# A change to a kernel

A Trainium2 kernel in raw Bass. Each change is traced through the code before it is run; then its result is given, and at the end why.

## The inputs

From the reference program:

~~~python
D_MODEL = 1024
BATCH = 1
SEQ = 1024
DEPTH = 1
DEC_BATCH = 1
DEC_SEQ = 32
PAST_LEN = 1024
CHUNK = 64
HA = 8
DKA = 128
DVA = 128
CONV_W = 4
QK_A = HA * DKA
VA = HA * DVA
C_CONV = 2 * QK_A + VA
HB = 8
DHB = 64
WB = HB * DHB
BAND_CHUNKS = 8
BAND_PAST = BAND_CHUNKS * CHUNK
REL_MIN = -(CHUNK - 1)
REL_MAX = 128
N_REL = REL_MAX - REL_MIN + 1
O_Z = C_CONV
O_B = O_Z + VA
O_A = O_B + HA
O_QKV_B = O_A + HA
O_GATE = O_QKV_B + 3 * WB
N_IN = O_GATE + 2 * D_MODEL
N_GROUPS = 4
EXP_PER_GROUP = 4
N_EXPERTS = N_GROUPS * EXP_PER_GROUP
D_EXPERT = 256
TOP_K = 2
ALPHA = (2 * DEPTH) ** 0.25
BETA_INIT = (8 * DEPTH) ** -0.25
LN_EPS = 1e-5
RMS_EPS = 1e-6
kernel_name = 'hybrid_streaming_encoder_step'
~~~

The reference program's inputs, by name, type and shape:

~~~text
x_prompt: float32 [1, 1024, 1024]
x_sample: float32 [1, 32, 1024]
c_prompt: float32 [1, 1024]
c_sample: float32 [1, 1024]
state_conv_a: float32 [1, 1, 3, 3072]
state_gdn: float32 [1, 1, 8, 128, 128]
cache_k_b: float32 [1, 1, 512, 8, 64]
cache_v_b: float32 [1, 1, 512, 8, 64]
ln_in_g: float32 [1024]
ln_in_b: float32 [1024]
w_mod: float32 [1, 1024, 6144]
b_mod: float32 [1, 6144]
w_in: float32 [1, 1024, 7696]
conv_w: float32 [1, 4, 3072]
a_log: float32 [1, 8]
dt_bias: float32 [1, 8]
gdn_norm_w: float32 [1, 128]
rel_bias: float32 [1, 8, 192]
w_up_a: float32 [1, 1024, 1024]
w_up_b: float32 [1, 512, 1024]
w_out: float32 [1, 1024, 1024]
ln1_g: float32 [1, 1024]
ln1_b: float32 [1, 1024]
w_rg: float32 [1, 1024, 4]
b_rg: float32 [1, 4]
w_re: float32 [1, 1024, 16]
b_re: float32 [1, 16]
w_gate_e: float32 [1, 16, 1024, 256]
w_up_e: float32 [1, 16, 1024, 256]
w_down_e: float32 [1, 16, 256, 1024]
ln2_g: float32 [1, 1024]
ln2_b: float32 [1, 1024]
~~~

## The kernel

This version passes the check below. Parts that the changes do not touch are left out, as marked.

~~~python
from contextlib import ExitStack
import numpy as np
import concourse.bass as bass
from concourse import mybir
F32 = mybir.dt.float32
F32R = mybir.dt.float32r
ALU = mybir.AluOpType
ACT = mybir.ActivationFunctionType
AX = mybir.AxisListType
P = 128
D = 1024
KD = D // P
PR = 1024
SR = 32
ROWS = PR + SR
TILES = PR // P + 1
PAD = TILES * P
NJ = 3
NW = ROWS // NJ
# ... lines 20 to 28 left out
DHB = 64
PAIRS = HB // 2
# ... lines 31 to 37 left out
MAXCH = 32
TCH = MAXCH + 4
RING = 4
TAB_E, TAB_S, TAB_END, TAB_N = 0, TCH, 2 * TCH, 2 * TCH + NE
# ... lines 42 to 53 left out
    def __init__(self, eng, sem, base=0):
        self.eng, self.sem, self.base, self.n = eng, sem, base, 0
# ... lines 56 to 63 left out
def flat2(ap):
    return ap.rearrange("p a b -> p (a b)")
# ... lines 66 to 69 left out
    def h(self, k, lo, hi):
        return [m[:, k, lo:hi] for m in self.hT]
# ... lines 72 to 85 left out
def sb(nc, ctx, name, shape, dtype=F32):
    return ctx.enter_context(nc.sbuf_tensor(name, shape, dtype))
def plain(ap):
    return ap.bitcast(F32)
def split_matmul(pe, out, lhsT, rhs, start, stop):
    (lh, ll), (rh, rl) = lhsT, rhs
    pe.matmul(out, lh, rh, start=start, stop=False)
    pe.matmul(out, lh, rl, start=False, stop=False)
    return pe.matmul(out, ll, rh, start=False, stop=stop)
# ... lines 95 to 100 left out
def phase_entry(nc, c):
# ... lines 102 to 104 left out
    LANE = P // GROUPS
    WM = 3
    BA = 2 * HA
# ... lines 108 to 110 left out
    with ExitStack() as ctx:
# ... lines 112 to 123 left out
        wba2 = [sb(nc, ctx, f"wba_{n}", [P, KD, BA], F32R) for n in ("high", "low")]
# ... lines 125 to 130 left out
        psm = ctx.enter_context(nc.psum_tensor("psm", [P, HALF], F32))
# ... lines 132 to 134 left out
        w_in = [c.sem(f"m_w{i}") for i in range(WM)]
# ... lines 136 to 138 left out
        c_in, id_in, small, lanes_zero, silu_done, nega_done, m_step, m_taken, b_ready, b_taken = (
            c.sem("n_" + n) for n in ("cin", "idin", "small", "lanes", "silu", "nega", "mstep", "mtaken", "bready", "btaken"))
# ... lines 141 to 143 left out
        dchain, eps_set, ba_T, g_raw, g_high, g_split = (
            c.sem("n_" + n) for n in ("chain", "eps", "baT", "graw", "ghigh", "gsplit"))
# ... lines 146 to 206 left out
                def high(w):
                    act.wait_ge(g_raw, 16 * (w + 1))
                    act.activation(c.w2[w][0][:, :, :], c.wraw[:, :, :], ACT.Copy).then_inc(g_high, 1)
# ... lines 210 to 239 left out
                def modulation(k):
                    pe.wait_ge(w_in[k % WM], 16 * (k // WM + 1))
                    for j in range(GROUPS):
                        mm = pe.matmul(psm[j * LANE:(j + 1) * LANE, :], lanes[:, k, :], wm[k % WM][:, j, :],
                                       start=(k == 0), stop=(k == KD - 1))
                    mm.then_inc(m_step, 1)
# ... lines 246 to 333 left out
def phase_deltanet(nc, c):
    d = c.d
    G3 = 3
    NGRP = TILES // G3
# ... lines 338 to 343 left out
    QB, KB, VB, ZB = range(4)
# ... lines 345 to 354 left out
    c.ahead = NEXT % 2
# ... lines 356 to 369 left out
        lo, hi = min(per * n, total), min(per * (n + 1), total)
# ... lines 371 to 378 left out
    use, count = {}, [0] * NGRP
# ... lines 380 to 389 left out
    with ExitStack() as ctx:
        def buf(name, shape):
            return sb(nc, ctx, name, shape)
        wraw, w2 = c.wraw, c.w2
# ... lines 394 to 403 left out
        HALVES = (slice(0, HB2), slice(HB2, P))
# ... lines 405 to 426 left out
        bank = [ctx.enter_context(nc.psum_tensor(f"bk{i}", [P, 512], F32)) for i in range(8)]
# ... lines 428 to 463 left out
        with nc.Block() as block:
# ... lines 465 to 469 left out
                def weights(w):
                    if w > EARLY:
                        weights_split(sp, w - 1)
                    head, b = jobs[w] if w < NEXT else (HA + 1, VB)
                    sp.dma_start(wraw[:, :, :], d["w_gdn"][head, b] if head < HA else d["w_att"][head - HA, b]).then_inc(s["w_raw"], 16)
# ... lines 475 to 513 left out
                def high(w):
                    if w > NEXT:
                        return
                    act.wait_ge(s["w_raw"], 16 * (w - EARLY + 1))
                    if w >= 2:
                        act.wait_ge(s["pj_ready"], NJ * (w - 1))
                    act.activation(w2[w % 2][0][:, :, :], wraw[:, :, :], ACT.Copy).then_inc(s["w_high"], 1)
# ... lines 521 to 687 left out
                def low(w):
                    if w > NEXT:
                        return
                    pool.wait_ge(s["w_high"], w - EARLY + 1)
                    hi, lo = w2[w % 2]
                    pool.tensor_tensor(lo[:, :, :], wraw[:, :, :], plain(hi[:, :, :]), ALU.subtract).then_inc(s["w_split"], 1)
# ... lines 694 to 713 left out
            def _(pe):
# ... lines 715 to 762 left out
                def norms(a):
                    pe.wait_ge(s["sq"], a + 1)
                    pe.wait_ge(free[1], use[a, "SQ", 1])
                    for t in range(TILES):
                        for rows in HALVES:
                            mm = pe.matmul(stg[1][rows, t:t + 1], tl(sqq, t)[:, rows], c.consts[:, C_ONE, 0:1], start=True, stop=True)
# ... lines 769 to 832 left out
                for i, m in enumerate((C_CUM, C_BLK, C_CH0, C_CH1)):
                    mm = pe.matmul(stg[0][:, i * TILES * HA:(i + 1) * TILES * HA], c.consts[:, m, :],
# ... lines 835 to 879 left out
            def _(dve):
# ... lines 881 to 910 left out
                def low(w):
                    dve.wait_ge(s["w_high"], w - EARLY + 1)
                    hi, lo = w2[w % 2]
                    dve.tensor_tensor(lo[:, :, :], wraw[:, :, :], plain(hi[:, :, :]), ALU.subtract).then_inc(s["w_split_v"], 1)
# ... lines 915 to 993 left out
                def second(h, a, name):
# ... lines 995 to 1048 left out
                    if name == "T_O":
                        dve.wait_ge(s["pj_taken"], 2 + NJ * (jobs.index((h, ZB)) + 1))
                        for g in range(NGRP):
                            src = take_from(dve, h, "T_O", g)
                            lo, hi = g * W3, min((g + 1) * W3, ROWS)
# ... lines 1054 to 1127 left out
def phase_attention(nc, c):
# ... lines 1129 to 1134 left out
    with ExitStack() as ctx:
        def buf(name, shape, dtype=F32):
            return sb(nc, ctx, name, shape, dtype)
        w = [buf(f"wa{i}", [P, KD, P]) for i in range(2)] + [c.wraw]
        w2 = [c.w2[1 - c.ahead], [buf(f"wa1_{n}", [P, KD, P], F32R) for n in ("high", "low")], c.w2[c.ahead]]
        qT = [c.raw[0], buf("qT1", [P, PAD])]
        kT = [c.raw[1], buf("kT1", [P, ROWS])]
        vT = c.raw[2]
# ... lines 1143 to 1148 left out
        yb = [buf(f"yb{i}", [P, ROWS]) for i in range(2)]
# ... lines 1150 to 1152 left out
        spare = [buf(f"spare{i}", [P, D]) for i in range(4)]
        sc = [ctx.enter_context(nc.psum_tensor(f"sc{i}", [P, 1024], F32)) for i in range(2)]
        pst = ctx.enter_context(nc.psum_tensor("pst", [P, 1024], F32))
        psy = ctx.enter_context(nc.psum_tensor("psy", [P, 512], F32))
        pj = ctx.enter_context(nc.psum_tensor("pja", [P, 512], F32))
# ... lines 1158 to 1167 stand in the diff
        def keys(t):
            if t == TILES - 1:
                return 0, KT, NKS
            first = max(0, t - KT + 1)
# ... lines 1172 to 1174 left out
        def unit(p, t, e):
            return 2 * (TILES * p + t) + e + 1
# ... lines 1177 to 1180 left out
        def job(p, o, j):
            return 3 * NJ * (p - 1) + NJ * o + j + 1
        with nc.Block() as block:
            @block.sync
            def _(sp):
                def weights(p):
                    for o, b in enumerate(ORDER):
                        if p == 1 and o == 0:
                            continue
                        if p > 1 and split(p - 1, o) > 0:
                            sp.wait_ge(s["w_split"], split(p - 1, o))
                        sp.dma_start(w[b][:, :, :], d["w_att"][p, b]).then_inc(s[f"w{b}"], 16)
# ... lines 1193 to 1199 left out
                        sp.wait_ge(s["y_ready"], tile(p - 1, TILES - 1))
                    sp.dma_start(kc[:, :], d["k_cache"][p]).then_inc(s["k_in"], 16)
                    sp.dma_start(vc[:, :, :], d["v_cache"][p]).then_inc(s["v_in"], 16)
                def outputs(p):
# ... lines 1204 to 1207 left out
                    sp.dma_start(d["kb_p"][p], kT[i][:, PR - BAND:PR]).then_inc(s["kv_out"], 16)
                    sp.dma_start(d["kb_s"][p], kT[i][:, PR:ROWS]).then_inc(s["kv_out"], 16)
# ... lines 1210 to 1212 left out
                def modulation(i):
                    m, k, half = 1 + i // (2 * KD), i // 2 % KD, i % 2
                    if i >= RM:
                        sp.wait_ge(s["m_step"], (i - RM) // 2 + 1)
                    sp.dma_start(ring[i % RM].rearrange("p (n c) -> p n c", n=2),
                                 d["w_mod"][4 * m + 2 * half:4 * m + 2 * half + 2, :, k, :].rearrange("n p c -> p n c")).then_inc(wm_in[i % RM], 16)
                def gate_rows(m):
                    out = d["gate_rows"].rearrange("(g s k) c -> g s (k c)", g=4, s=2)
                    sp.wait_ge(s["m_taken"], 2 * m)
                    for g, sec in enumerate(ROW_SECTIONS):
                        for n in (2 * sec, 2 * sec + 1):
                            if n // 4 == m:
                                lo = n % 4 * 32
                                sp.dma_start(out[g][:, n % 2 * 512:n % 2 * 512 + 512], mod[lo:lo + 2, m - 1, :]).then_inc(s["rows_out"], 16)
                rows = d["b_mod"].rearrange("(m j c) -> j m c", m=3, j=4)
                sp.wait_ge(s["bm_zero"], 1)
                for j in range(4):
                    sp.dma_start(mod[32 * j:32 * j + 2, :, :], rows[j, 1:3].unsqueeze(0).to_broadcast([2, 2, 512])).then_inc(s["bm_in"], 16)
                sp.wait_ge(c.toep, 16 * HB)
                tables(0)
                weights(1)
                cache(0)
                for p in range(PAIRS):
                    if p == PAIRS - 1:
                        sp.wait_ge(s["sc_ready"], tile(p - 1, TILES - 1))
                        modulation(len(early))
                        sp.wait_ge(s["kv_out"], 64 * p)
# ... lines 1240 to 1248 stand in the diff
                        sp.wait_ge(s["w_split"], split(PAIRS - 1, 2))
                        sp.dma_start(c.wraw[:, :, :], d["w_gates"][0, 0]).then_inc(s["g_in"], 16)
                        for i in range(len(early)):
                            modulation(i)
                    if p + 2 < PAIRS:
                        weights(p + 2)
                    if p + 1 < PAIRS:
                        cache(p + 1)
                    else:
                        for i in range(RM, 2 * MSTEPS):
                            modulation(i)
                        for m in (1, 2):
                            gate_rows(m)
                    sp.wait_ge(s["y_taken"], tile(p, TILES - 1))
# ... lines 1263 to 1267 left out
            def _(act):
                def high(p, o):
                    b = ORDER[o]
                    if p == 1 and o == 0:
                        return
                    act.wait_ge(s[f"w{b}"], 16 * (p if o > 0 else p - 1))
                    if p > 1:
                        act.wait_ge(s["pj_ready"], job(p - 1, o, NJ - 1))
                    act.activation(w2[b][0][:, :, :], w[b][:, :, :], ACT.Copy).then_inc(s["w_high"], 1)
                def take(p, o, j):
                    act.wait_ge(s["pj_ready"], job(p, o, j))
# ... lines 1279 to 1287 left out
                def take_v(p, j):
                    act.wait_ge(s["vt_ready"], NJ * p + j + 1)
                    if p >= 2:
                        act.wait_ge(s["y_ready"], tile(p - 2, TILES - 1))
# ... lines 1292 to 1299 left out
                def soft(p, t, e):
                    nk = keys(t)[2]
                    act.wait_ge(s["x_ready"], unit(p, t, e))
                    if tile(p, t) > 2:
                        act.wait_ge(s["pt_ready"], unit(p, t, e) - 4)
                    act.activation(pr[tile(p, t) % 2][e][:, 0:nk], x[e][:, 0:nk], ACT.Exp, scale=SCALE, bias=num[:, e, 1:2],
                                   accum_out=num[:, e, 2:3]).then_inc(s["p_ready"], 1)
                def turned(p, t, e):
                    n = keys(t)[1]
                    act.wait_ge(s["pt_ready"], unit(p, t, e))
                    if t > 0 or p > 0:
                        act.wait_ge(s["y_ready"], tile(p, t) - 1)
# ... lines 1312 to 1315 left out
                        a = act.activation(pt[e][:, 0:BAND], pst[:, 0:BAND], ACT.Copy)
                    a.then_inc(s["pt_taken"], 1)
                for j in range(NJ):
                    take_v(0, j)
# ... lines 1320 to 1329 stand in the diff
                            soft(p, i, 0)
                            soft(p, i, 1)
                        if 1 <= i <= TILES:
                            turned(p, i - 1, 0)
                            turned(p, i - 1, 1)
                        if p + 1 < PAIRS and i < TILES:
# ... lines 1336 to 1341 stand in the diff
            @block.tensor
            def _(pe):
                def product(p, o, j, out):
                    b = ORDER[o]
                    if j == 0 and (p > 1 or o > 0):
                        pe.wait_ge(s["w_split"], split(p, o))
                    n = job(p, o, j)
                    if n > 1:
                        pe.wait_ge(s["pj_taken"], n - 1)
                    for k in range(KD):
                        mm = split_matmul(pe, out[:, 0:NW], [m[:, k, :] for m in w2[b]],
                                          c.h(k, j * NW, (j + 1) * NW), start=(k == 0), stop=(k == KD - 1))
                        if k == KD - 1:
                            mm.then_inc(s["pj_ready"], 1)
                        yield
                def products(p):
                    for o in range(3):
                        for j in range(NJ):
                            yield from product(p, o, j, pj)
                def turn_v(p, j):
                    if j == 0 and p > 0:
                        pe.wait_ge(s["pj_taken"], job(p, 0, NJ - 1))
# ... lines 1364 to 1369 left out
                    tr.then_inc(s["vt_ready"], 1)
                def scores(p, t):
                    if t == 0 and p == 0:
                        pe.wait_ge(s["qz"], 1)
# ... lines 1374 to 1381 left out
                    for a, b in cuts:
                        for e in range(2):
                            lo, hi = e * DHB, e * DHB + DHB
# ... lines 1385 to 1388 left out
                            mm = pe.matmul(sc[e][:, a:b], qT[p % 2][lo:hi, t * P:(t + 1) * P], rhs, start=True, stop=True)
# ... lines 1390 to 1399 left out
                def values(p, t, vjobs):
                    first, n, _ = keys(t)
                    pe.wait_ge(s["pt_taken"], unit(p, t, 1))
                    if t > 0 or p > 0:
                        pe.wait_ge(s["y_taken"], tile(p, t) - 1)
# ... lines 1405 to 1407 left out
                    for k in range(n):
                        m = SR if t == TILES - 1 and k == n - 1 else P
                        for e in range(2):
# ... lines 1411 to 1415 left out
                            mm = pe.matmul(psy[cols, 0:P], lhsT, pt[e][0:m, k * P:(k + 1) * P],
                                           start=(k == 0), stop=(k == n - 1))
                    mm.then_inc(s["y_ready"], 1)
                for j in range(NJ):
                    turn_v(0, j)
                def modulation():
                    pe.wait_ge(s["pj_taken"], job(PAIRS - 1, 2, NJ - 1))
                    for i in range(MSTEPS):
                        k = i % KD
                        for half in range(2):
                            n = 2 * i + half
                            pe.wait_ge(wm_in[n % RM], 16 * (n // RM + 1))
                        if i == KD:
                            pe.wait_ge(s["m_taken"], 2)
                        for j in range(4):
                            mm = pe.matmul(pj[32 * j:32 * j + 32, :], c.sc[:, k, :],
# ... lines 1432 to 1437 stand in the diff
                        for _ in range(n):
                            next(fill, None)
                    for i in range(TILES + 2):
                        if i < TILES:
                            scores(p, i)
                        vjob = p + 1 < PAIRS and NJ <= i < 2 * NJ
                        if vjob:
                            pe.wait_ge(s["y_taken"], tile(p, i - 3))
                            turn_v(p + 1, i - NJ)
                        last = p == PAIRS - 1
                        step(0 if last else FILL)
# ... lines 1449 to 1460 stand in the diff
                dve.memset(mod[:, :, :], 0.0).then_inc(s["bm_zero"], 1)
                dve.memset(qT[0][:, ROWS:PAD], 0.0)
                dve.memset(qT[1][:, ROWS:PAD], 0.0).then_inc(s["qz"], 1)
                def soft(st, p, t, e):
                    nk, b0 = keys(t)[2], bcol(t)
                    if unit(p, t, e) > 2:
                        dve.wait_ge(s["p_ready"], unit(p, t, e) - 2)
                    dve.wait_ge(s["sc_ready"], tile(p, t))
                    dve.memset(waits[:, :], 0.0)
                    st.link(dve.tensor_tensor_reduce(x[e][:, 0:nk], sc[e][:, 0:nk], bias[:, e, b0:b0 + nk],
                                                     1.0, -3.0e38, ALU.add, ALU.max, num[:, e, 0:1]))
                    dve.tensor_scalar(num[:, e, 1:2], num[:, e, 0:1], -SCALE, None, ALU.mult).then_inc(s["x_ready"], 1)
                def norm(st, p, t, e):
                    nk = keys(t)[2]
                    dve.wait_ge(s["p_ready"], unit(p, t, e))
# ... lines 1476 to 1478 left out
                def out(p, t):
                    r = rows_of(t)
                    dve.wait_ge(s["y_ready"], tile(p, t))
                    if p >= 2 and t == 0:
                        dve.wait_ge(s["yb_out"], 16 * (p - 1))
                    dve.tensor_copy(yb[p % 2][:, t * P:t * P + r], psy[:, 0:r]).then_inc(s["y_taken"], 1)
                def take_mod(m):
                    if m == 0:
                        dve.wait_ge(s["bm_in"], 64)
                    dve.wait_ge(s["m_step"], KD * (m + 1))
                    for h in range(2):
                        lo, sec = 64 * h, 2 * (m + 1) + h
                        dve.scalar_tensor_tensor(out=mod[lo:lo + 64, m, :], in0=pj[lo:lo + 64, :], scalar=1.0 if sec in (2, 4, 5) else 0.0,
                                                 in1=mod[lo:lo + 64, m, :], op0=ALU.add, op1=ALU.add).then_inc(s["m_taken"], 1)
                def low(p, o):
                    b = ORDER[o]
                    dve.wait_ge(s["w_high"], split(p, o))
                    if p > 1:
                        dve.wait_ge(s["pj_ready"], job(p - 1, o, NJ - 1))
                    dve.tensor_tensor(w2[b][1][:, :, :], w[b][:, :, :], plain(w2[b][0][:, :, :]),
                                      ALU.subtract).then_inc(s["w_split"], 1)
                for p in range(PAIRS):
                    st = Chain(dve, s["chain"], PER * p)
# ... lines 1502 to 1506 left out
                        st.mark(dve.memset(bias[CH:P, e, 0:CH], -1e30))
                        st.mark(dve.memset(bias[0:CH, e, W - CH:W], -1e30))
                    st.wait()
# ... lines 1510 to 1520 stand in the diff
                            norm(st, p, i, 0)
                            norm(st, p, i, 1)
                        if i >= 2:
                            out(p, i - 2)
                        if p == 0 and i in (0, 1):
                            low(1, i + 1)
                        if p + 2 < PAIRS and i in (NJ, 2 * NJ, 3 * NJ):
                            low(p + 2, i // NJ - 1)
# ... lines 1529 to 1531 left out
def phase_merge(nc, c):
    d = c.d
    RAW_Y, RG, RU = 2, 4, 4
    GATES = 2 * KD
    JOBS = GATES + 2 * KD
    B0, A0 = GATES, GATES + KD
    NY = PAIRS + HA
    def depth(j):
        return PAIRS if B0 <= j < A0 else KD
    with ExitStack() as ctx:
        raw = [c.wraw, sb(nc, ctx, "wx1", [P, KD, P])]
        w2 = [c.w2[c.ahead], c.w2[1 - c.ahead]]
# ... lines 1544 to 1549 stand in the diff
        w_in = [[c.sem(f"x_w{i}{h}") for h in range(2)] for i in range(2)]
        y_in = [c.sem(f"x_y{i}") for i in range(RAW_Y)]
        w_high, w_split, y_high, y_split, g_ready, g_taken, u_ready, u_taken, mixed = (c.sem("x_" + n) for n in (
            "whigh", "wsplit", "yhigh", "ysplit", "g", "gtaken", "u", "utaken", "mixed"))
        def source(j):
            if j < B0:
                return d["w_gates"][j // 2, j % 2]
            return d["w_up_b"][j - B0] if j < A0 else d["w_up_a"][j - A0]
        def half(j, h):
            return slice(h * depth(j) // 2, (h + 1) * depth(j) // 2)
        def y_parts(i):
            return [m[:, i, :] for m in yb2] if i < PAIRS else [m[:, i - PAIRS, :] for m in c.hT]
        def cols(n):
            return slice(n * NW, (n + 1) * NW)
        def y_after(j):
            if 2 <= j < 2 + PAIRS:
                return [j - 2]
            if B0 <= j < A0:
                return [PAIRS + j - B0]
            return []
        with nc.Block() as block:
# ... lines 1571 to 1578 stand in the diff
                    if i >= RAW_Y:
# ... lines 1580 to 1590 stand in the diff
                sp.wait_ge(u_ready, NJ * KD)
                for k in range(0, KD, 2):
                    sp.dma_start(c.wo[:, k:k + 2, :], d["w_out"][:, k:k + 2, :]).then_inc(c.wo_in, 16)
            @block.gpsimd
            def _(pool):
                c.retire(pool)
            @block.tensor
            def _(pe):
# ... lines 1599 to 1606 stand in the diff
                                yield n
# ... lines 1608 to 1614 stand in the diff
                            pe.wait_ge(g_taken, NJ * j + n - RG + 1)
                        next(step).then_inc(g_ready, 1)
                for j in range(B0, JOBS):
                    ys = yb2 if j < A0 else c.hT
                    first = NJ * (j - B0)
                    step = product(j, {B0: 0, A0: PAIRS}, lambda n: psu[(first + n) % RU], lambda k, n: [m[:, k, cols(n)] for m in ys])
                    for n in step:
                        if first + n >= RU:
                            pe.wait_ge(u_taken, first + n - RU + 1)
                        next(step).then_inc(u_ready, 1)
# ... lines 1625 to 1644 stand in the diff
                    for i in y_after(j):
                        act.wait_ge(y_in[i % RAW_Y], 16 * (i // RAW_Y + 1))
                        act.activation(y_parts(i)[0], yraw[i % RAW_Y][:, :], ACT.Copy).then_inc(y_high, 1)
            @block.vector
            def _(dve):
                def low(j):
# ... lines 1651 to 1660 stand in the diff
                    if j >= B0:
                        q = 1 if j < A0 else 0
                        row = (j - B0) % KD
                        for n in range(NJ):
                            use, g = NJ * (j - B0) + n, gate[q][:, row, cols(n)]
                            dve.wait_ge(u_ready, use + 1)
                            dve.tensor_tensor(g, psu[use % RU][:, 0:NW], g, ALU.mult).then_inc(u_taken, 1)
                            if q == 0:
                                dve.wait_ge(u_taken, use + 1)
                                dve.tensor_tensor(g, g, gate[1][:, row, cols(n)], ALU.add).then_inc(mixed, 1)
                    if j + 2 < JOBS:
                        low(j + 2)
                    for i in y_after(j):
                        hi, lo = y_parts(i)
                        dve.wait_ge(y_high, i + 1)
                        dve.tensor_tensor(lo, yraw[i % RAW_Y][:, :], plain(hi), ALU.subtract).then_inc(y_split, 1)
                dve.wait_ge(mixed, NJ * KD)
def phase_residual(nc, c):
    d = c.d
    NR = NG + NE
    GRP = P // 4
    SEQ = [TILES - 1] + list(range(TILES - 1))
    LAST = TILES - 1
    QW = D // 4
    with ExitStack() as ctx:
# ... lines 1686 to 1688 left out
        mix2 = [[sb(nc, ctx, f"mix{i}_{n}", [P, KD, P], F32R) for n in ("high", "low")] for i in range(2)]
# ... lines 1690 to 1703 left out
        psy = [ctx.enter_context(nc.psum_tensor(f"py{i}", [P, 1024], F32)) for i in range(2)]
        pst = ctx.enter_context(nc.psum_tensor("pt_x1", [P, KD, P], F32))
        psr = ctx.enter_context(nc.psum_tensor("p_rt", [P, 512], F32))
        psg = ctx.enter_context(nc.psum_tensor("p_g", [P, 512], F32))
# ... lines 1708 to 1710 left out
        gts_in, s_done, ys_in, g_ready, g_taken = (c.sem("r_" + n) for n in ("gts", "sdone", "ysin", "gready", "gtaken"))
        l1_in, r_in, y_ready, var_ready, std_ready, x1_ready, h2_ready, xT, ha, chain, rt, res, init, h_part, x_part = (
# ... lines 1713 to 1718 left out
        with nc.Block() as block:
            @block.sync
            def _(sp):
# ... lines 1722 to 1727 left out
                def gates(g):
                    sp.dma_start(gt[:, g, 0, :], rows[g, 0].partition_broadcast(P)).then_inc(gt_in[g], 16)
# ... lines 1730 to 1750 left out
            def _(pe):
                def sample():
                    pe.wait_ge(c.wo_in, 16 * KD // 2)
                    for k in range(KD):
                        for q in range(4):
                            mm = pe.matmul(flat2(pst[:, :, :])[q * GRP:(q + 1) * GRP, 0:QW], c.mixT[:, k, PR:ROWS],
# ... lines 1757 to 1768 left out
                def route(i):
# ... lines 1770 to 1775 left out
                    for k in range(KD):
                        q = k % 4
                        mm = pe.matmul(psg[q * GRP:(q + 1) * GRP, i % 2 * P:i % 2 * P + r], wr[:, k, :], h2T[i % 2][:, k, 0:r],
# ... lines 1779 to 1787 left out
                for i in range(1, TILES):
# ... lines 1789 to 1794 left out
                    if i == 1:
                        for k in range(KD):
                            pe.wait_ge(wo_low, k + 1)
                            for h in range(2):
                                mm = product(k, h)
                        mm.then_inc(y_ready, 2)
                    else:
                        for h in range(2):
                            for k in range(KD):
                                mm = product(k, h)
# ... lines 1805 to 1862 left out
            def _(dve):
                st = Chain(dve, chain)
                def mix_down(i):
# ... lines 1866 to 1868 left out
                    high, low = mix2[i % 2]
# ... lines 1870 to 1956 left out
def dispatch(nc, c, psc, pso):
# ... lines 1958 to 1968 left out
    sel, before = (buf(n, [P, TILES + 1, NE]) for n in ("sel", "before"))
# ... lines 1970 to 1975 left out
    low = buf("low", [P, 2, TILES], mybir.dt.int32)
# ... lines 1977 to 1985 left out
    chain, e_in, e_out, sel_ready, sum_ready, cnt_ready, small, spots, rows_T, cell, picked = (
# ... lines 1987 to 2001 left out
    def counts_and_rows(pe):
# ... lines 2003 to 2007 left out
        for j in range(2):
            pe.wait_ge(spots, j + 1)
            for t in range(TILES):
                r = rows_of(t)
                for half in (slice(0, P // 2), slice(P // 2, P)):
                    mm = pe.matmul(pso[half, 0:2 * TCH], spot[0:r, j, t, half], flat2(payload[0:r, j, t, :, :]),
# ... lines 2014 to 2129 left out
def phase_experts(nc, c):
    d = c.d
    KS, PIECE = 6, 2
    PIECES = KS // PIECE
    with ExitStack() as ctx:
# ... lines 2135 to 2138 left out
        xs = [[sb(nc, ctx, f"xs{i}_{n}", [P, KS, P], F32R) for n in ("high", "low")] for i in range(2)]
        ws = [[sb(nc, ctx, f"ws{i}_{n}", [P, KS, 2 * DE], F32R) for n in ("high", "low")] for i in range(2)]
# ... lines 2141 to 2153 left out
        all_out, summed, neg_made, squared, var_ready, std_ready, norm, y_ready, y_out, chain, eps_set = (c.sem("f_" + n) for n in (
            "allout", "sum", "neg", "sq", "var", "std", "norm", "y", "yout", "chain", "eps"))
        psT = ctx.enter_context(nc.psum_tensor("psT", [P, KD, P], F32))
        psU = [ctx.enter_context(nc.psum_tensor(f"psU{i}", [P, 512], F32)) for i in range(2)]
        psA = ctx.enter_context(nc.psum_tensor("psA", [P, 512], F32))
        psD = ctx.enter_context(nc.psum_tensor("psD", [P, 1024], F32))
        first_loads, first_gathers, counts_and_rows, exponents, route = dispatch(nc, c, psD[:, 0:512], psD[:, 512:1024])
        tabled, routed = c.sem("e_tabled"), c.sem("e_routed")
        g_in, idx_ready, pdone, o_out = c.g_in, c.idx_ready, c.pool_done, [c.sem(f"e_o{i}") for i in range(2)]
        (w_high, w_low, xT, xTa, xTd, up, sgd, a, aTt, aTs, dn, od, experts_ready, init, gt_in, gt_made, picked, mixed, dest_ready) = (
            c.sem("e_" + n) for n in ("whigh", "wlow", "xT", "xTa", "xTd", "up", "sg", "a", "aT", "aTs", "dn", "od",
                                      "ready", "init", "gtin", "gtmade", "picked", "mixed", "dest"))
# ... lines 2166 to 2169 left out
        def walk(eng, split, turn, first, turn2, second, lead=lambda: None):
# ... lines 2171 to 2195 left out
        with nc.Block() as block:
            @block.sync
            def _(sp):
# ... lines 2199 to 2215 left out
                with sp.Fori(1, NE // RING) as m:
                    for e in range(RING):
                        last = sp.value_load(c.table[0:1, bass.ds(RING * m + (e - RING + TAB_END), 1)], min_val=0, max_val=MAXCH)
# ... lines 2219 to 2273 left out
            def _(pe):
# ... lines 2275 to 2283 left out
                def first(n, b):
# ... lines 2285 to 2294 left out
                    for i in range(KS, KD):
                        mm = pe.matmul(psU[b][:, :], xgT[b][:, i - KS, :], c.wgu[:, bass.ds(place, 1), i, :].rearrange("p a c -> p (a c)"),
# ... lines 2297 to 2304 left out
                def second(n, b, k):
# ... lines 2306 to 2308 left out
                    for h in range(2):
                        for i in range(DE // P):
                            mm = pe.matmul(psD[:, h * 512:(h + 1) * 512], aT[b][:, i, :],
# ... lines 2312 to 2359 left out
            def _(dve):
# ... lines 2361 to 2367 left out
                def index(n, b):
                    dve.wait_ge(xT, n + 1)
                    dve.tensor_copy(idx[b][:, :], c.rows[:, bass.ds(n, 1)]).then_inc(idx_ready, 1)
# ... lines 2371 to 2373 left out
                def gates():
                    dve.wait_ge(gt_in, 32)
                    dve.tensor_scalar(flat2(gt[:, :, :]), flat2(gt[:, :, :]), 1.0 / ALPHA, None, ALU.mult).then_inc(gt_made, 1)
                    dve.wait_ge(gt_made, 1)
                    dve.tensor_tensor(gt[:, 1, :], gt[:, 1, :], gt[:, 0, :], ALU.subtract).then_inc(gt_made, 1)
                    dve.wait_ge(gt_made, 2)
                def turn(n, b, k):
                    dve.wait_ge(xTa, n + 2)
                    high, low = xs[b]
                    dve.tensor_tensor(low[:, :, :], psT[:, 0:KS, :], plain(high[:, :, :]), ALU.subtract).then_inc(xTd, 1)
                    index(n + 2, b)
                def split(n, b):
                    place = dve.value_load(c.table[0:1, bass.ds(n + TAB_S, 1)], min_val=0, max_val=RING - 1)
                    high, low = ws[b]
# ... lines 2388 to 2453 left out
def layout(i):
    a = {k: np.asarray(v) for k, v in i.items()}
    w_in = a["w_in"][0]
# ... lines 2457 to 2488 left out
SCRATCH = {"gate_rows": (8 * KD, P), "x0": (ROWS, D), "ya": (HA, P, ROWS), "yb": (PAIRS, P, ROWS),
           "table": (HB, 768), "g_rows": (2, HA, PAD), "toeplitz": (HB, P, KT * P), "x1": (ROWS + P, D), "h2": (ROWS, D)}
OUTPUTS = {"gdn_p": (HA, P, P), "gdn_s": (HA, P, P), "tail": (P, HA, 3, 6), "kb_p": (PAIRS, P, BAND),
           "kb_s": (PAIRS, P, SR), "vb_p": (PAIRS, P, BAND // P, P), "vb_s": (PAIRS, SR, P), "y": (ROWS, D)}
def build(nc, d):
    with ExitStack() as ctx:
# ... lines 2495 to 2500 left out
        c.rows, c.weights, c.second, c.dest = (sb(nc, ctx, n, [P, TCH]) for n in (
            "slot_row_cols", "slot_weights", "slot_second", "slot_dest"))
        c.table = ctx.enter_context(nc.sbuf_tensor("table", [1, NTAB], mybir.dt.int32))
        c.toep = ctx.enter_context(nc.semaphore("toep"))
        with ExitStack() as mixers, ExitStack() as inputs:
            c.hT_at = (nc.sbuf_base + 31) // 32 * 32
            c.hT = [sb(nc, inputs, f"hT_{n}", [P, KD, ROWS], F32R) for n in ("high", "low")]
            c.wraw = sb(nc, inputs, "wraw", [P, KD, P])
            c.w2 = [[sb(nc, inputs, f"w{i}_{n}", [P, KD, P], F32R) for n in ("high", "low")] for i in range(2)]
            with ExitStack() as part, ExitStack() as mid:
                c.tok = sb(nc, part, "tok", [P, HA, NQ, TILES])
                c.tail = sb(nc, part, "tail", [P, HA, 3, 6])
                c.sc = sb(nc, part, "silu_lanes", [P, KD, P // 4])
                with ExitStack() as first:
                    c.ba = sb(nc, first, "ba", [P, TILES, 2 * HA])
# ... lines 2516 to 2521 stand in the diff
            mixers.enter_context(nc.sbuf_tensor("wo_room", [P, 2 * PAIRS, ROWS], F32, side="right"))
            c.wo_at = nc.sbuf_top
            c.wo = nc.alloc_sbuf_tensor_at("wo_raw", [P, KD, D], F32, offset=c.wo_at)
            c.wo_in = ctx.enter_context(nc.semaphore("wo_in"))
# ... lines 2526 to 2528 left out
        c.lng2, c.lnb2 = (sb(nc, ctx, n, [P, D]) for n in ("l2g", "l2b"))
        c.ln_in = ctx.enter_context(nc.semaphore("l2_in"))
        with ExitStack() as part:
            c.wgu_at = (nc.sbuf_base + 31) // 32 * 32
            c.wgu = sb(nc, part, "wgu", [P, RING, KD, 2 * DE])
            c.wdn = sb(nc, part, "wdn", [P, RING, DE // P, D])
            c.w_in = [ctx.enter_context(nc.semaphore(f"w_in{i}")) for i in range(RING)]
            c.xg = [sb(nc, part, f"xg{i}", [P, D]) for i in range(2)]
            c.idx = [part.enter_context(nc.sbuf_tensor(f"idx{i}", [P, 1], mybir.dt.int32)) for i in range(2)]
            c.waits = sb(nc, part, "wait_cell", [P, 3])
            c.g_in = [ctx.enter_context(nc.semaphore(f"g_in{i}")) for i in range(2)]
            c.idx_ready, c.pool_done = (ctx.enter_context(nc.semaphore(n)) for n in ("idx_ready", "pool_done"))
# ... lines 2541 to 2562 left out
~~~

## The check

Each version is built for the chip and then run in the instruction-level simulator with its race detector on. The run must end, and the outputs must be finite and agree with the reference within bounds. A version can fail by a data race, a semaphore race, a deadlock, NaN or inf, wrong values, a read of memory that it has not written, or a refusal by the build. The simulator fills memory that was never written with NaN and refuses most reads of bytes that still belong to an earlier tile.

## Change 1, to the kernel above

~~~diff
--- before.py
+++ after.py
@@ -1158,10 +1158,12 @@
         s = {n: c.sem("a_" + n) for n in (
             "w0", "w1", "w2", "w_high", "w_split", "bias_in", "bias", "k_in", "v_in", "yb_out", "kv_out",
             "pj_ready", "pj_taken", "vt_ready", "vt_taken", "sc_ready", "x_ready", "p_ready", "p_norm", "pt_ready",
-            "pt_taken", "y_ready", "y_taken", "chain", "qz", "bm_in", "bm_zero", "g_in", "g_high", "m_step",
+            "pt_taken", "y_ready", "y_taken", "chain", "qz", "bm_in", "bm_zero", "g_in", "g_high", "g_split", "g_ready", "m_step",
             "m_taken", "rows_out")}
         early = [flat2(w[b][:, :, :]) for b in range(2)] + [spare[i][:, :] for i in range(4)]
-        ring = early + [m[:, 0:D] for m in (qT[0], kT[0], flat2(v[0][:, :, :]), vT)]
+        ring = early + [m[:, 0:D] for m in (qT[0], kT[0], flat2(v[0][:, :, :]))]
+        gate_bank = [sc[0][:, 0:512], sc[0][:, 512:1024], sc[1][:, 0:512]]
+        GATE_AT = (2, TILES + 1)
         RM, MSTEPS = len(ring), 2 * KD
         wm_in = [c.sem(f"a_wm{i}") for i in range(RM)]
         STEPS = {1: 2, 2: 1, 3: 2, 4: 1, 5: 2, 6: 1, 7: 2, 8: 1, 9: 2, 10: 2}
@@ -1240,9 +1242,10 @@
                         modulation(len(early) + 1)
                         sp.wait_ge(s["y_ready"], tile(p - 1, TILES - 1))
                         modulation(len(early) + 2)
-                        sp.wait_ge(s["vt_ready"], NJ * PAIRS)
-                        modulation(len(early) + 3)
                     outputs(p)
+                    if p == PAIRS - 1:
+                        sp.wait_ge(s["g_split"], 1)
+                        sp.dma_start(c.wraw[:, :, :], d["w_gates"][0, 1]).then_inc(s["g_in"], 16)
                     if p + 1 < PAIRS:
                         tables(p + 1)
                     if p + 2 == PAIRS:
@@ -1320,10 +1323,11 @@
                     high(1, j)
                 for p in range(PAIRS):
                     for i in range(TILES + 2):
-                        if p == PAIRS - 1 and i == TILES + 1:
-                            act.wait_ge(s["g_in"], 16)
-                            act.wait_ge(s["pj_ready"], job(p, 0, NJ - 1))
-                            act.activation(c.w2[c.ahead][0][:, :, :], c.wraw[:, :, :], ACT.Copy).then_inc(s["g_high"], 1)
+                        if p == PAIRS - 1 and i in GATE_AT:
+                            g = GATE_AT.index(i)
+                            act.wait_ge(s["g_in"], 16 * g + 16)
+                            act.wait_ge(s["pj_ready"], job(p, g, NJ - 1))
+                            act.activation(c.w2[c.ahead ^ g][0][:, :, :], c.wraw[:, :, :], ACT.Copy).then_inc(s["g_high"], 1)
                         if p + 1 < PAIRS and NJ <= i < 2 * NJ:
                             take_v(p + 1, i - NJ)
                         if i < TILES:
@@ -1336,6 +1340,9 @@
                             take(p + 1, i // NJ, i % NJ)
                             if p + 2 < PAIRS and i % NJ == NJ - 1:
                                 high(p + 2, i // NJ)
+                for n in range(NJ):
+                    act.wait_ge(s["g_ready"], n + 1)
+                    act.activation(vT[:, n * NW:(n + 1) * NW], gate_bank[n][:, 0:NW], ACT.Copy)
             @block.gpsimd
             def _(pool):
                 c.retire(pool)
@@ -1432,6 +1439,20 @@
                                            ring[(2 * i + j // 2) % RM][:, j % 2 * 512:j % 2 * 512 + 512], start=(k == 0), stop=(k == KD - 1))
                         mm.then_inc(s["m_step"], 1)
                         yield
+                def gates():
+                    pe.wait_ge(s["x_ready"], unit(PAIRS - 1, TILES - 1, 1))
+                    pe.wait_ge(s["g_split"], 1)
+                    for n in range(NJ):
+                        for k in range(KD):
+                            mm = split_matmul(pe, gate_bank[n][:, 0:NW], [m[:, k, :] for m in c.w2[c.ahead]],
+                                              c.h(k, n * NW, (n + 1) * NW), start=(k == 0), stop=(k == KD - 1))
+                            if k == KD - 1:
+                                mm.then_inc(s["g_ready"], 1)
+                            yield
+                gate = gates()
+                def gate_steps(count):
+                    for _ in range(count):
+                        next(gate, None)
                 for p in range(PAIRS):
                     fill = products(p + 1) if p + 1 < PAIRS else modulation()
                     def step(n):
@@ -1449,12 +1470,19 @@
                         if i >= 2:
                             values(p, i - 2, NJ * (p + 1) + (i - NJ + 1 if vjob else NJ if p + 1 < PAIRS and i >= 2 * NJ else 0))
                         step(min(1, STEPS.get(i, 0)) if last else FILL)
+                        if last and i >= TILES:
+                            gate_steps(1)
                         if 1 <= i <= TILES:
                             turn(p, i - 1, 0)
                         step(max(0, STEPS.get(i, 0) - 1) if last else FILL)
+                        if last and i == TILES:
+                            gate_steps(2)
                         if 1 <= i <= TILES:
                             turn(p, i - 1, 1)
                         step(0 if last else FILL)
+                        if last and i == TILES:
+                            gate_steps(2)
+                gate_steps(NJ * KD)
             @block.vector
             def _(dve):
                 PER = 4 + 4 * TILES
@@ -1510,11 +1538,12 @@
                     for i in range(TILES + 2):
                         if p == PAIRS - 1 and i == 6:
                             take_mod(0)
-                        if p == PAIRS - 1 and i == TILES + 1:
-                            hi, lo = c.w2[c.ahead]
-                            dve.wait_ge(s["g_high"], 1)
-                            dve.wait_ge(s["pj_ready"], job(p, 0, NJ - 1))
-                            dve.tensor_tensor(lo[:, :, :], c.wraw[:, :, :], plain(hi[:, :, :]), ALU.subtract)
+                        if p == PAIRS - 1 and i in GATE_AT:
+                            g = GATE_AT.index(i)
+                            hi, lo = c.w2[c.ahead ^ g]
+                            dve.wait_ge(s["g_high"], g + 1)
+                            dve.wait_ge(s["pj_ready"], job(p, g, NJ - 1))
+                            dve.tensor_tensor(lo[:, :, :], c.wraw[:, :, :], plain(hi[:, :, :]), ALU.subtract).then_inc(s["g_split"], 1)
                         if i < TILES:
                             soft(st, p, i, 0)
                             soft(st, p, i, 1)
@@ -1544,6 +1573,7 @@
         yraw = [sb(nc, ctx, f"y_raw{i}", [P, ROWS]) for i in range(RAW_Y)]
         yb2 = [nc.alloc_sbuf_tensor_at(f"yb_{n}", [P, PAIRS, ROWS], F32R, offset=c.wo_at + i * PAIRS * ROWS * 4)
                for i, n in enumerate(("high", "low"))]
+        first_gate = nc.alloc_sbuf_tensor_at("gate_first", [P, ROWS], F32, offset=c.vT_at)
         gate = [c.mixT, sb(nc, ctx, "gate_b", [P, KD, ROWS])]
         psg = [ctx.enter_context(nc.psum_tensor(f"pg{i}", [P, 512], F32)) for i in range(RG)]
         psu = [ctx.enter_context(nc.psum_tensor(f"pu{i}", [P, 512], F32)) for i in range(RU)]
@@ -1571,8 +1601,8 @@
             @block.sync
             def _(sp):
                 def weights(j):
-                    if j > 2:
-                        sp.wait_ge(w_split, 2 * (j - 2))
+                    if j > 3:
+                        sp.wait_ge(w_split, 2 * (j - 3))
                     for h in range(2):
                         sp.dma_start(raw[j % 2][:, half(j, h), :], source(j)[:, half(j, h), :]).then_inc(w_in[j % 2][h], 16)
                 def y_rows(i):
@@ -1580,11 +1610,13 @@
                         sp.wait_ge(y_split, i - RAW_Y + 1)
                     src = d["yb"][i] if i < PAIRS else d["ya"][i - PAIRS]
                     sp.dma_start(yraw[i % RAW_Y][:, :], src).then_inc(y_in[i % RAW_Y], 16)
-                weights(1)
                 for i in range(RAW_Y):
+                    if i == 2:
+                        weights(2)
                     y_rows(i)
                 for j in range(2, JOBS):
-                    weights(j)
+                    if j > 2:
+                        weights(j)
                     for i in y_after(j - 2):
                         if i + RAW_Y < NY:
                             y_rows(i + RAW_Y)
@@ -1599,8 +1631,8 @@
                 def product(j, lead, out, rhs):
                     for n in range(NJ):
                         for k in range(depth(j)):
-                            if n == 0 and j > 0 and k in (0, depth(j) // 2):
-                                pe.wait_ge(w_split, 2 * (j - 1) + 1 + k // (depth(j) // 2))
+                            if n == 0 and j > 1 and k in (0, depth(j) // 2):
+                                pe.wait_ge(w_split, 2 * (j - 2) + 1 + k // (depth(j) // 2))
                             if n == 0 and j in lead:
                                 pe.wait_ge(y_split, lead[j] + k + 1)
                             if k == 0:
@@ -1608,7 +1640,7 @@
                             mm = split_matmul(pe, out(n)[:, 0:NW], [m[:, k, :] for m in w2[j % 2]], rhs(k, n),
                                               start=(k == 0), stop=(k == depth(j) - 1))
                         yield mm
-                for j in range(B0):
+                for j in range(1, B0):
                     step = product(j, {}, lambda n: psg[(NJ * j + n) % RG], lambda k, n: c.h(k, n * NW, (n + 1) * NW))
                     for n in step:
                         if NJ * j + n >= RG:
@@ -1625,20 +1657,20 @@
             def free(eng, j):
                 if j >= B0:
                     eng.wait_ge(u_ready, NJ * (j - B0 + 1))
-                elif j >= 0:
-                    eng.wait_ge(g_ready, NJ * (j + 1))
+                elif j > 0:
+                    eng.wait_ge(g_ready, NJ * j)
             @block.scalar
             def _(act):
                 def high(j):
                     free(act, j - 2)
                     for h in range(2):
-                        act.wait_ge(w_in[j % 2][h], 16 * ((j + 1) // 2))
+                        act.wait_ge(w_in[j % 2][h], 16 * (j // 2))
                         act.activation(w2[j % 2][0][:, half(j, h), :], raw[j % 2][:, half(j, h), :], ACT.Copy).then_inc(w_high, 1)
-                high(1)
+                act.activation(gate[0][:, 0, :], first_gate[:, :], ACT.Sigmoid).then_inc(g_taken, NJ)
                 for j in range(JOBS):
-                    if j < B0:
+                    if 0 < j < B0:
                         for n in range(NJ):
-                            act.wait_ge(g_ready, NJ * j + n + 1)
+                            act.wait_ge(g_ready, NJ * (j - 1) + n + 1)
                             act.activation(gate[j % 2][:, j // 2, cols(n)], psg[(NJ * j + n) % RG][:, 0:NW], ACT.Sigmoid).then_inc(g_taken, 1)
                     if j + 2 < JOBS:
                         high(j + 2)
@@ -1651,10 +1683,9 @@
                     free(dve, j - 2)
                     hi, lo = w2[j % 2]
                     for h in range(2):
-                        dve.wait_ge(w_high, 2 * (j - 1) + h + 1)
+                        dve.wait_ge(w_high, 2 * (j - 2) + h + 1)
                         dve.tensor_tensor(lo[:, half(j, h), :], raw[j % 2][:, half(j, h), :], plain(hi[:, half(j, h), :]),
                                           ALU.subtract).then_inc(w_split, 1)
-                low(1)
                 for j in range(JOBS):
                     if j == B0:
                         dve.wait_ge(g_taken, NJ * B0)
@@ -2516,6 +2547,7 @@
                     c.run(phase_entry)
                     c.raw = [mid.enter_context(nc.sbuf_tensor(f"raw{i}", [P, PAD if i == 0 else RAW], F32, side="right"))
                              for i in range(3)]
+                    c.vT_at = nc.sbuf_top
                     c.run(phase_deltanet)
                 c.run(phase_attention)
             c.mixT = mixers.enter_context(nc.sbuf_tensor("mixT", [P, KD, ROWS], F32, side="right"))
~~~

### Trace

1. Hunks in the diff's order.
 - Attention names: semaphores `g_split` and `g_ready` are added, `ring` drops `vT` (10 entries become 9), and `gate_bank` (three banks of `sc`) and `GATE_AT = (2, 10)` appear.
 - SP: `modulation(len(early) + 3)` and its `vt_ready` wait go; a second load of `c.wraw` (`w_gates[0, 1]`) follows `outputs(3)`.
 - ACT: two gate copies into `c.w2[c.ahead ^ g]`; at the end, three copies from `gate_bank` into `vT`.
 - PE: generator `gates()` with its steps.
 - DVE: two gate splits incrementing `g_split`.
 - Merge: `first_gate` at `c.vT_at`; SP loads, PE counts, ACT and DVE counts are rebased so that jobs 0 and 1 come ready from attention.
 - Build: `c.vT_at = nc.sbuf_top` after the `raw` tensors.

2. Ring of 9. `modulation(i)` writes slot `i % 9` and for i >= 9 waits `m_step >= (i - 9)//2 + 1`. For i=9, the slot's old user is load 0, read in step 0, and the wait is 1. For i=31, load 22 is read in step 11, and the wait is 12. PE waits `wm_in[n % RM]` at `16 * (n // RM + 1)`, which follows RM. Loads 0–5 are issued at p=2, 6–8 at p=3, and 9–31 by the loop. None is missing.

3. Can SP's new wait `g_split >= 1` block PE? Load 9 comes behind it. Step 4 needs loads 8 and 9, and STEPS gives steps 0,1 at i=1, 2 at i=2, and 3,4 at i=3. `g_split` 1 comes from DVE at the top of i=2, which needs ACT's copy at i=2. That copy needs `g_in >= 16` (issued at p=2) and V's product of pair 3, already done in pair 2's loop. ACT's i=1 `turned(3, 0)` needs PE's turn at i=1, with early slots only. So the printed lines show no cycle; the waits inside `outputs` are left out.

4. `c.wraw` and the weight pairs. The second load follows `g_split` 1; DVE's read precedes that increment, and ACT's read precedes `g_high` 1, on which DVE waited. For g=1 the target is `c.w2[1 - c.ahead]`, which is `w2[0]` of attention. Whichever place `ORDER` gives it, ACT has by i=10 taken all nine jobs of pair 3 (`take` at i=0..8 of pair 2), so its old readers are finished. DVE follows through `g_high` 2. These writes are ordered.

5. `gate_bank`. Does DVE still read `sc` when PE starts gate products? `gates()` waits `x_ready >= unit(3, 8, 1)`, the last soft unit. That increment sits on the `tensor_scalar` which reads the maximum from the `st.link`ed reduction. The last `scores` is at i=8. Each product takes one bank, [128, 352] out of 512, so its start flag clears no other group; pst, psy and pj lie elsewhere. PE reaches the wait at i=9, after everything DVE needs for soft(3, 8). Step totals: 1+2+2 at i=9, 1 at i=10, then up to 24 more, which exhausts the 24 yields. ACT reads bank n only after `g_ready >= n + 1`. The accumulation is sound.

6. `vT` and `first_gate`. ACT overwrites `vT` after `take_v(3, 2)`, which waited `vt_ready`, so PE's transposes have read it. `vT` is no ring slot now. In merge, the bytes at `c.vT_at` are read by ACT's first sigmoid. `mixT` is later allocated on the right, where `raw` stood; the area may fall inside later rows of `mixT`. Row 0 is the far end, 33792 bytes below the top, while the three raws take near 13 KiB if RAW is near ROWS. Rows 4 or so are written by ACT only at j=8, after PE has waited on `g_taken` and ACT on `g_ready`, which follow the read. The exact RAW is on a left-out line.

7. `then_inc(g_taken, NJ)` on ACT: an increment of 3 resembles the printed `mm.then_inc(y_ready, 2)`. Count after it is 3, as three sigmoids gave before. PE starts at j=1: for n=1, `NJ*1+1 = 4`, wait `g_taken >= 1`, met. `g_ready` is rebased: job 1 gives 1..3 and ACT waits `NJ*(j-1)+n+1`; `free(j)` waits `NJ*j`. These agree.

8. Merge weights, counts. Job 2 is the first split: `w_high` 1,2 and `w_split` 1,2. PE at j=2 waits `2*0+1`. SP for j=4 waits `2*(4-3) = 2`, the split of job 2, previous owner of `raw[0]`. ACT's `high(2)` waits `w_in[0][h] >= 16 * (2//2) = 16`, so it expects the load of job 2. The numbers fit, provided `weights(2)` is issued.

9. Who issues `weights(2)`? The old `weights(1)` line is gone, and the loop is
 `for i in range(RAW_Y): if i == 2: weights(2); y_rows(i)`.
 The phase sets `RAW_Y, RG, RU = 2, 4, 4`, and no hunk alters that. So i takes 0 and 1: the condition never holds. The following loop has `if j > 2: weights(j)`, so its j=2 trip skips the load too. No other line loads `raw[0]` for job 2.

10. Following it by hand.
 - SP: y_rows(0), y_rows(1); j=2 issues nothing (`y_after(0)` is empty); j=3 loads `raw[1]`, incrementing `w_in[1]`; `y_after(1)` is empty; j=4 waits `w_split >= 2`.
 - ACT: sigmoid of `first_gate`, then at j=0 `high(2)`: `free(0)` waits nothing, then it waits `w_in[0][0] >= 16`, value 0.
 - DVE: `low(2)` at j=0 waits `w_high >= 1`, which only ACT increments.
 - PE: job 1's products run, then job 2 waits `w_split >= 1`.
 The remaining increments of `w_in[0]` come from SP's j=4 load and later ones, all behind `w_split >= 2`, which needs DVE, which needs ACT, which needs `w_in[0]`. The cycle is closed and no other engine can open it; it holds on every schedule.

11. Weighing. Attention's additions trace clean as far as printed, and nothing found there fails earlier. An allocation surprise around `c.vT_at` is a small residual. The unissued load of job 2's weights is certain: the merge phase is expected to stop with SP, ACT, DVE and PE waiting on each other. The forecast is a deadlock.

Verdict before the run: it deadlocks (chance of passing: 2 in 100).

### Result

The version read memory that it had not written, or went out of bounds.

~~~text
RuntimeError: Attempt to read data for sbuf tensor gate_first_13354 (id: 129) accessed memory that's potentially conflicting with
  - raw2 (line 2548, 
~~~

## Trying a fix

The message, cut after `raw2 (line 2548,`, refuses a read through `gate_first`, the name of merge's `first_gate`, because the bytes still belong to `raw2`, which attention calls `vT`. ACT's last three copies write the gate sums through `vT`, and merge's first sigmoid reads them through a new tensor at `c.vT_at` that nothing has written. The `first_gate` line of the change set this off. A repair needs one tensor name for both the write and the read. Allocating the alias in attention does this without holding on to a `raw` tensor after its stack closes. The same run would next meet the fault of step 9: with `RAW_Y` at 2, `i == 2` never holds, so `weights(2)` is never issued and must be called ahead of the loop.

~~~diff
--- before.py
+++ after.py
@@ -1141,4 +1141,5 @@
         kT = [c.raw[1], buf("kT1", [P, ROWS])]
         vT = c.raw[2]
+        c.first_gate = nc.alloc_sbuf_tensor_at("gate_first", [P, ROWS], F32, offset=c.vT_at)
         v = [buf(f"v{i}", [P, TILES, P]) for i in range(2)]
         kc, vc = buf("kc", [P, BAND]), buf("vc", [P, BAND // P, P])
@@ -1343,5 +1344,5 @@
                 for n in range(NJ):
                     act.wait_ge(s["g_ready"], n + 1)
-                    act.activation(vT[:, n * NW:(n + 1) * NW], gate_bank[n][:, 0:NW], ACT.Copy)
+                    act.activation(c.first_gate[:, n * NW:(n + 1) * NW], gate_bank[n][:, 0:NW], ACT.Copy)
             @block.gpsimd
             def _(pool):
@@ -1574,5 +1575,5 @@
         yb2 = [nc.alloc_sbuf_tensor_at(f"yb_{n}", [P, PAIRS, ROWS], F32R, offset=c.wo_at + i * PAIRS * ROWS * 4)
                for i, n in enumerate(("high", "low"))]
-        first_gate = nc.alloc_sbuf_tensor_at("gate_first", [P, ROWS], F32, offset=c.vT_at)
+        first_gate = c.first_gate
         gate = [c.mixT, sb(nc, ctx, "gate_b", [P, KD, ROWS])]
         psg = [ctx.enter_context(nc.psum_tensor(f"pg{i}", [P, 512], F32)) for i in range(RG)]
@@ -1611,7 +1612,6 @@
                     src = d["yb"][i] if i < PAIRS else d["ya"][i - PAIRS]
                     sp.dma_start(yraw[i % RAW_Y][:, :], src).then_inc(y_in[i % RAW_Y], 16)
+                weights(2)
                 for i in range(RAW_Y):
-                    if i == 2:
-                        weights(2)
                     y_rows(i)
                 for j in range(2, JOBS):
~~~

Three copies of 352 columns fill all 1056 columns of `gate_first`, so the sigmoid reads bytes written under its own name. `weights(2)` brings `w_in[0]` to the 16 that `high(2)` awaits, and the count for job 4 becomes 32, as coded. The alias takes no new space. The main risk is that the simulator objects to an alias written while `raw2` is live, or that a left-out line touches those bytes. A pass is more likely than not. Chance of passing: 77 in 100.

The patched version passed the check.

The run confirms that one name for the copies and the sigmoid, together with an issued `weights(2)`, lets the version pass; it was not run on a chip. The rename leaves bytes and instructions as they were and answers only the ownership check. The moved `weights(2)` cures a real hang, though no run tested that hunk alone. Nothing of the change is given up. That no left-out line gets in the way of the alias is borne out by the run alone, not by the printed lines.

## Why change 1 failed

The deciding rule comes from the check's own statement: the simulator refuses most reads of bytes that still belong to an earlier tile, so equal addresses are not enough. Before the change merge read nothing that attention had left in these bytes: its gate for job 0 came from its own product in `psg`. The second fault, which no run showed, has a plain rule: a wait on `w_in[0]` needs a load that is not itself behind that wait.

On a chip this read alone would likely be harmless: a name is no part of an address. What `c.run` puts between phases is not printed. Not run: the missing `weights(2)` would hang the same version later, on a chip too.

The trace in hindsight. Step 6 went wrong. It set down "the bytes at `c.vT_at` are read by ACT's first sigmoid" and then asked only about overlap with `mixT`. It assumed that equal bytes suffice and did not ask under which name they were written. `vT = c.raw[2]`, the alias at `c.vT_at`, and the absence of any write to `first_gate` were all printed, as was the refusal rule.

Step 10 lists ACT's "sigmoid of `first_gate`" before `high(2)` and passes over it, though that read stops the run before the wait on `w_in[0]`. Step 11 therefore ranked the faults wrongly.

The deadlock of steps 9 and 10 is sound on the printed lines. It lay behind the refused read, so no run shows it. The recounts in steps 7 and 8 hold.

To carry over. When a change carries data between phases through a tensor placed by `alloc_sbuf_tensor_at` over older bytes, check that the writer uses the reader's tensor name. Rank two faults by where each engine meets them in its own stream.
